# A change to a kernel

A Trainium2 kernel in raw Bass. Each change is traced through the code before it is run; then its result is given, and at the end why.

## The inputs

From the reference program:

~~~python
D_MODEL = 1024
BATCH = 1
SEQ = 256
DEPTH = 1
MEM_TOKENS = 256
EPS = 1e-6
MLA_HEADS = 8
MLA_NOPE = 64
MLA_ROPE = 32
MLA_V = 64
MLA_Q_RANK = 256
MLA_KV_RANK = 128
ROPE_BASE = 10000.0
Q_BLOCK = 128
HY_WIDTH = D_MODEL - MLA_HEADS * MLA_V
HY_ORDER = 2
HY_DIRS = 2
HY_BANDS = 16
HY_EMB = 1 + 2 * HY_BANDS
HY_FFN = 64
HY_TARGET = 1e-2
HY_FAST_PCT = 0.3
HY_SLOW_PCT = 1.5
OFF_Q = 0
OFF_KV = OFF_Q + MLA_Q_RANK
OFF_KR = OFF_KV + MLA_KV_RANK
OFF_HY = OFF_KR + MLA_ROPE
IN_COLS = OFF_HY + 3 * HY_WIDTH
MEM_HEADS = 4
MEM_HEAD_DIM = D_MODEL // MEM_HEADS
N_GROUPS = 4
EXPERTS_PER_GROUP = 8
TOP_K_IN_GROUP = 2
D_EXPERT = 256
D_MIX = D_MODEL
D_LRU = D_MIX // 2
D_ATTN = D_MIX - D_LRU
N_LRU_BLOCKS = 8
LRU_BLOCK = D_LRU // N_LRU_BLOCKS
CONV_WIDTH = 4
LRU_C = 8.0
N_HEADS = 8
HEAD_DIM = D_ATTN // N_HEADS
MOBA_BLOCK = 256
MOBA_TOPK = 3
Q_CHUNK = 32
REL_BUCKETS = 32
REL_MAX_DIST = 128
N_EXPERTS = N_GROUPS * EXPERTS_PER_GROUP
EXPERT_TOPK = 2
MOE_ROWS = 128
N_MOD = 6
def setup_inputs(seed=0):
    out = dict(first_inputs(seed))
    for name, value in second_inputs(seed + 1).items():
        if name != "x":
            out[name + "_2"] = value
    return out
def setup_inputs(seed=0):
    import zlib
    import numpy as np
    out = dict(_drawn_inputs(seed))
    spreads = {}
    factors = {'q_norm_g': 2.975,
     'hy_freq': 5.737,
     'attn_out_g': 3.166,
     'hy_out_g': 2.954,
     'cross_norm_g': 8.0,
     'mem_norm_g': 5.685,
     'ffn_norm_g': 3.702,
     'b_route_group': 7.656,
     'b_route_expert': 4.25,
     'final_norm_g': 20.798,
     'b_ada_2': 3.617,
     'conv_b_2': 8.0,
     'w_gate_a_2': 3.259,
     'b_gate_a_2': 64.0,
     'b_gate_x_2': 23.312,
     'rel_bias_2': 2.814,
     'norm_lru_g_2': 94.589,
     'norm_attn_g_2': 79.118,
     'ln1_b_2': 2.69,
     'b_router_group_2': 38.42,
     'b_router_expert_2': 60.756,
     'ln2_b_2': 2.76}
    for name, (base, spread) in spreads.items():
        noise = np.random.default_rng([zlib.crc32(name.encode()), seed]).standard_normal(out[name].shape)
        drawn = base * np.exp(spread * noise) if base else spread * noise
        out[name] = __import__('jax').numpy.asarray(drawn.astype(out[name].dtype))
    for name, factor in factors.items():
        out[name] = (out[name] * factor).astype(out[name].dtype)
    return out
~~~

## The kernel

This version passes the check below. Parts that the changes do not touch are left out, as marked.

~~~python
from contextlib import ExitStack
import concourse.bass as bass
import numpy as np
from concourse import mybir
F32 = mybir.dt.float32
F32R = mybir.dt.float32r
I32 = mybir.dt.int32
ALU = mybir.AluOpType
ACT = mybir.ActivationFunctionType
AXX = mybir.AxisListType.X
P = 128
S = 256
D = 1024
KD = D // P
TT = S // P
H1, NOPE, ROPE, VD = 8, 64, 32, 64
QR, KVR = 256, 128
LAT = QR + KVR + ROPE
HW = 512
ORDER = 2
EMB, FFN = 33, 64
XH, XHD = 4, 256
# ... lines 23 to 27 left out
SORTED = NPAIR + WIN
NX = NPAIR // WIN
RING = 4
SLOT = 3 * KD * FE
EPS1, EPS2 = 1e-6, 1e-5
ALPHA = float(2.0 ** 0.25)
LRU_C = 8.0
# ... lines 35 to 51 left out
NCOL = _n
# ... lines 53 to 58 left out
NTAB = _n
def _tables():
# ... lines 61 to 85 left out
    scale = (NOPE + ROPE) ** -0.5
# ... lines 87 to 102 left out
    filt = np.concatenate([split(sinm), split(cos0)], 1).astype(f)
# ... lines 104 to 107 left out
    feat = np.zeros((P, S), f)
    feat[:EMB] = z
# ... lines 110 to 114 left out
    onehot = np.zeros((P, 2 * S), f)
    onehot[bucket, np.arange(2 * S)] = 1
    return t, dft, filt, feat, onehot
UNITS = [("filt", 2048 + 2048 + 512 + 256 + 256 + 64 + 64), ("lat", KD * LAT), ("hy0", KD * HW), ("hy1", KD * HW), ("hy2", KD * HW),
# ... lines 119 to 121 left out
                           "ada8", "ada9")]
UNITS1 = len(UNITS)
UNITS2 = [(n, 4096) for n in ("win0", "ada10", "ada11", "win2", "win3", "win1", "win4", "wp0", "wp1")]
PLACE = {n: i for i, (n, _) in enumerate(UNITS)}
MOE_AT = [UNITS1, UNITS1 + NE + len(UNITS2)]
# ... lines 127 to 134 stand in the diff
    STAGES += ([(f"ada{_h}", 1)] if _h < 6 else []) + [(f"pT{_h}", 1)] \
        + ([(f"adac{_h}", 1)] if _h < 6 else []) + ([(f"sc{_h + 2}", 1)] if _h + 2 < H1 else []) + [(f"pv{_h}", 1)]
    if _h == 2:
        STAGES += [("cv0", 2)]
    if _h == 5:
        STAGES += [("zs1", 4)]
STAGES += [("cv1", 2), ("memT", 4), ("mk", 4), ("mv", 4), ("mixT", 4), ("wo", 4), ("cT", 4), ("mq", 4),
           ("xs0", 1), ("xs1", 1)]
for _h in range(XH):
    STAGES += ([(f"ada{6 + _h}", 1)] if _h < 2 else []) + [(f"xT{_h}", 1)] \
        + ([(f"adac{6 + _h}", 1)] if _h < 2 else []) + ([(f"xs{_h + 2}", 1)] if _h + 2 < XH else []) + [(f"xv{_h}", 1)]
STAGES += [("mo", 4)]
# ... lines 147 to 150 left out
STAGES += _moe_stages(1)
STAGES += [("ada10", 1), ("ada11", 1)]
# ... lines 153 to 191 left out
def two_blocks(nc, A, out):
    ctx = ExitStack()
    with ctx:
# ... lines 195 to 197 left out
        def sem(name):
            if name not in made:
                made[name] = ctx.enter_context(nc.semaphore(name))
            return made[name]
        tab = sb("tab", [P, NTAB])
        col = sb("col", [P, NCOL])
        X = sb("X", [P, TT, D])
# ... lines 205 to 210 left out
        mod = sb("mod", [P, 48])
        cm = sb("cm", [P, KD, 32])
        AR = 17408
        with ExitStack() as again:
            def twice(name, shape):
                return again.enter_context(nc.sbuf_tensor(name, shape, F32))
            ring = twice("ring", [P, RING, SLOT])
# ... lines 218 to 222 left out
        bank = [ctx.enter_context(nc.psum_tensor(f"bank{i}", [P, 512], F32)) for i in range(8)]
        bias_rows = nc.dram_tensor("bias_rows", (H1, 2 * S), F32, kind="Internal").ap()
        def three(ap, a):
            return ap.rearrange("p (a b) -> p a b", a=a)
        HT = three(HTf[:, :], KD)
        XN = three(XNf[:, :], TT)
        def T(name, rows=P):
            return tab[0:rows, TAB_AT[name]:TAB_AT[name] + dict(TABS)[name]]
        def C(name, k=0, w=1, rows=P):
            return col[0:rows, COL_AT[name] + k:COL_AT[name] + k + w]
# ... lines 233 to 236 left out
            assert used["st"] <= 352
            return st[:, used["st"] - n:used["st"]]
        def area(at, n):
            assert at + n <= AR
            return arena[:, at:at + n]
# ... lines 242 to 248 stand in the diff
        k_c0 = [area(6144 + 2560 * n, 512) for n in range(ORDER)]
        filt_f, filt_b = area(6656, 512), area(7168, 512)
        env = three(area(7680, 1024), 2)
        hytok = area(9216, 3072).rearrange("p (t w c) -> p t w c", t=TT, w=3)
        Z = hytok[:, :, 2, :]
# ... lines 254 to 257 left out
        arg, turn = area(13568, 256), area(13824, 256)
        lat = three(area(14336, TT * LAT), TT)
        latTb = three(area(15360, 1024), 4)
        h1, h2 = area(16384, 256), area(16640, 256)
# ... lines 262 to 268 left out
        low_x, low_m = three(XNf[:, :], KD), three(area(12288, 2048), KD)
        QX, oT = three(area(0, 2048), KD), three(area(2048, 2048), KD)
        xsT, ysT = three(area(0, KD * SORTED), KD), three(area(KD * SORTED, KD * SORTED), KD)
        at = 2 * KD * SORTED
# ... lines 273 to 302 left out
        def take(pe, stage, j=0):
            b, use = place(stage, j)
            assert use == taken[b], (stage, j, taken)
            taken[b] += 1
            if use:
                pe.wait_ge(sem(f"bank_free{b}"), use)
            return bank[b]
        def full(last, stage, j=0):
            last.then_inc(sem(f"bank_full{place(stage, j)[0]}"), 1)
        def got(eng, stage, j=0):
            b, use = place(stage, j)
            eng.wait_ge(sem(f"bank_full{b}"), use + 1)
            return bank[b]
# ... lines 316 to 320 left out
        def expert_banks(b):
            base = place(f"yTa{b}", 0)[0]
            at = [bank[(base + i) % 8] for i in range(6)]
            return at[4], at[5], at[0:2], at[2:4]
        def slot(i):
            return i % RING
        def arrived(eng, name):
            i = PLACE[name]
            eng.wait_ge(sem(f"slot_full{slot(i)}"), 16 * (i // RING + 1))
            return ring[:, slot(i), :]
        def vacated(sp, i):
# ... lines 332 to 334 left out
            for b, m in enumerate(MOE_AT):
                if m <= prev < m + NE:
                    sp.wait_ge(sem(f"down_done{b + 1}"), prev - m + 1)
# ... lines 338 to 341 left out
            sp.wait_ge(sem(f"bank_full{b}"), use + 1)
# ... lines 343 to 351 left out
        def high(act, name, chunks):
            arrived(act, name)
            for c in chunks:
                if c >= 2:
                    if name in ("wp0", "wp1") and c == 3:
                        got(act, f"wpa{name[2]}", 1)
                    else:
                        act.wait_ge(sem("w_used"), 2 * SPLIT.index(name) + c - 1 - (name == "wp1"))
                w, h = part_at(name, c)
                nc.scalar.activation(R(h), w, ACT.Copy).then_inc(sem("w_high"), 1)
        def low(dve, name, chunks):
            for c in chunks:
                dve.wait_ge(sem("w_high"), chunks_to(name, c))
                w, h = part_at(name, c)
                nc.vector.tensor_tensor(R(w), w, R(h), ALU.subtract).then_inc(sem("w_low"), 1)
        def ada_sum(i):
            return ring[:, slot(PLACE[f"ada{i}"]), 4096:4608]
        ssq_x, rstd_x = stat(2), stat(2)
# ... lines 370 to 384 left out
        sp_l, sp8 = stat(28), stat(4)
        sp8n = stat(4)
# ... lines 387 to 403 left out
        def _(sp):
            def load(i, src, width):
                vacated(sp, i)
                sp.dma_start(ring[:, slot(i), 0:width], src).then_inc(sem(f"slot_full{slot(i)}"), 16)
            def experts(b):
# ... lines 409 to 414 left out
                with sp.Fori(RING, NE - RING + 1, RING) as e0:
                    for r in range(RING):
                        s = slot(base + r)
                        src = w[bass.ds(e0 + r, 1)].rearrange("a p f -> p (a f)")
                        sp.wait_ge(sem(f"gu_done{b + 1}"), e0 + (r - RING + 1))
                        sp.dma_start(ring[:, s, 0:GU], src[:, 0:GU]).then_inc(sem(f"slot_full{s}"), 16)
                        sp.wait_ge(sem(f"down_done{b + 1}"), e0 + (r - RING + 1))
                        sp.dma_start(ring[:, s, GU:SLOT], src[:, GU:SLOT]).then_inc(sem(f"slot_down{r}"), 16)
                s = slot(base)
                sp.wait_ge(sem("routed"), b + 1)
                n = sp.value_load(tabi[0:1, 48:49], min_val=0, max_val=NX - 1)
                sp.wait_ge(sem(f"down_done{b + 1}"), NE - RING + 1)
                with sp.If(n > 0):
                    with sp.Fori(0, n) as j:
                        e = sp.value_load(tabi[0:1, bass.ds(40 + j, 1)], min_val=0, max_val=NE - 1)
                        sp.wait_ge(sem(f"extra_down{b + 1}"), j + 1)
                        sp.dma_start(ring[:, s, :], w[bass.ds(e, 1)].rearrange("a p f -> p (a f)")
# ... lines 432 to 445 stand in the diff
                                 ).then_inc(sem("skip"), 16)
            n = experts(0)
            for i, (name, width) in enumerate(UNITS2):
                if slot(MOE_AT[0] + NE + i) == slot(MOE_AT[0]) and i < RING:
                    sp.wait_ge(sem("extra_down1"), n + 1)
                load(MOE_AT[0] + NE + i, A[name], width)
            experts(1)
            sp.wait_ge(sem("stored"), 16 * TT)
        @block.tensor
        def _(pe):
            mm, tr = nc.tensor.matmul, nc.tensor.transpose
            def transposed(stage, src, n, ready_sem):
                ps = [take(pe, stage, j) for j in range(n // 2)]
# ... lines 459 to 465 left out
            def banks_of(stage):
                return [(stage, j) for j in range(4)]
# ... lines 468 to 475 left out
            def token_out(stage, units, x, x_low, src, banks=((0, 1), (2, 3)), between=lambda c: None):
                for name, js in zip(units, banks):
                    cols = dict(UNITS + UNITS2)[name] // KD
                    for c in range(CHUNKS):
                        if c == 0:
                            ps = [take(pe, stage, j) for j in js]
                        ready(pe, *src[c])
                        pe.wait_ge(sem("w_low"), chunks_to(name, c))
                        wl, wh = part_at(name, c)
                        for a in range(2):
                            k = 2 * c + a
                            for t in range(TT):
                                tok = slice(t * P, (t + 1) * P)
                                last = three_pass(ps[t][:, 0:cols], ((x[:, k, tok], x_low[:, k, tok]), (wh[:, a, :], wl[:, a, :])),
                                                  k == 0, k == KD - 1)
                                if k == KD - 1:
                                    full(last, stage, js[t])
                        if c < 2:
                            last.then_inc(sem("w_used"), 1)
                        between(c)
            def channel_out(stage, units, x, x_low, src):
                for u, name in enumerate(units):
                    ps = [take(pe, stage, 2 * u + i) for i in range(2)]
                    for c in range(CHUNKS):
                        channel_chunk(stage, u, name, c, ps, x, x_low, src)
            def channel_chunk(stage, u, name, c, ps, x, x_low, src):
# ... lines 502 to 504 left out
                for a in range(2):
                    k = 2 * c + a
                    for i in range(4):
# ... lines 508 to 511 left out
                        if k == KD - 1 and i % 2:
                            full(last, stage, 2 * u + i // 2)
                if c < 2:
                    last.then_inc(sem("w_used"), 1)
            fw = ring[:, slot(PLACE["filt"]), :]
            w3, sin_m, cos_0 = fw[:, 0:2048], three(fw[:, 4096:4608], TT), three(fw[:, 4608:4864], TT)
            feat, fw1, fw2 = fw[0:EMB, 4864:5120], fw[0:EMB, 5120:5184], fw[0:FFN, 5184:5248]
# ... lines 519 to 527 stand in the diff
                for t in range(TT):
                    ps = take(pe, f"hyT{third}", t)
                    for i in range(4):
                        last = tr(ps[:, i * P:(i + 1) * P], conv_t[:, i, t * P:(t + 1) * P], ident)
                    full(last, f"hyT{third}", t)
            def filters(n):
                pe.wait_ge(sem("sine"), 2)
                pe.wait_ge(sem("h2_one"), 1)
                for t in range(TT):
                    for d in range(2):
                        ps = take(pe, f"f3_{n}", 2 * t + d)
                        c = (2 * n + d) * HW
                        full(mm(ps[:, :], h2[0:FFN + 1, t * P:(t + 1) * P], w3[0:FFN + 1, c:c + HW],
# ... lines 541 to 548 stand in the diff
                    for t in range(TT):
                        last = mm(ps[:, :], m[:, t, :], src[:, t, :], start=t == 0, stop=t == TT - 1)
                    full(last, f"sp{n}", j)
            def z_spectrum(n):
                if n == 0:
# ... lines 554 to 557 left out
                for f in range(TT):
                    for j, m in ((2 * f, fwd_c), (2 * f + 1, fwd_s)):
                        ps = take(pe, f"zs{n}", j)
                        for t in range(TT):
                            last = mm(ps[:, :], m[:, t, f * P:(f + 1) * P], Z[:, t, :], start=t == 0, stop=t == TT - 1)
                        full(last, f"zs{n}", j)
            def convolve(n):
                pe.wait_ge(sem("product"), TT * (n + 1))
                for t in range(TT):
                    ps = take(pe, f"cv{n}", t)
                    for f in range(TT):
                        mm(ps[:, :], inv_c[:, f, t * P:(t + 1) * P], spec_r[:, f, :], start=f == 0, stop=False)
                        last = mm(ps[:, :], inv_s[:, f, t * P:(t + 1) * P], spec_i[:, f, :],
                                  start=False, stop=f == TT - 1)
                    full(last, f"cv{n}", t)
            def ada(i):
                w = three(arrived(pe, f"ada{i}")[:, 0:4096], KD)
                ps = take(pe, f"ada{i}")
                for k in range(KD):
                    g = 32 * (k % 4)
                    last = mm(ps[g:g + 32, :], cm[:, k, :], w[:, k, :], start=k < 4, stop=k >= 4)
                full(last, f"ada{i}")
            def ada_col(i):
                ready(pe, f"ada{i}")
                ps = take(pe, f"adac{i}")
# ... lines 583 to 597 stand in the diff
            for j, srcs in ((0, (lat[:, :, 0:P], lat[:, :, P:QR])), (1, (lat[:, :, QR:QR + KVR], krb))):
                ps = take(pe, "latT", j)
                for a, src in enumerate(srcs):
                    for t in range(TT):
                        last = tr(ps[:, a * S + t * P:a * S + (t + 1) * P], src[:, t, :], ident)
                full(last, "latT", j)
            channel_out("hy2", ["hy2"], HT, low_x, banks_of("hT"))
            hyena_tok(1)
            w = arrived(pe, "mla")
            wq, wk, wv = three(w[:, 0:2048], 2), w[:, 2048:2560], w[:, 2560:3072]
            for j in range(2):
                ready(pe, "latT", j)
            for j in range(4):
                ps = take(pe, "uq", j)
# ... lines 612 to 648 left out
            pe.wait_ge(sem("cm"), 1)
# ... lines 650 to 712 left out
            def moe(b):
# ... lines 714 to 786 left out
                def step(e, r, count, first=()):
# ... lines 788 to 792 left out
                    pe.wait_ge(sem(f"slot_full{slot(base + r)}"), count)
# ... lines 794 to 823 left out
                down(ring[:, slot(base + NE - 1), :]).then_inc(sem(f"down_done{b}"), 1)
# ... lines 825 to 1001 left out
        def _(act):
            A_ = nc.scalar.activation
            steps = [0]
            def link(ins):
                steps[0] += 1
                ins.then_inc(sem("act_step"), 1)
                act.wait_ge(sem("act_step"), steps[0])
# ... lines 1009 to 1018 left out
            def channel_evac(stage, dst, n, scale, bias=None, even=0):
                for j in range(even, n, 2):
                    ps = got(act, stage, j)
                    for a in range(2):
                        k = 2 * j + a
                        src = ps[:, a * S:(a + 1) * S]
                        if scale is None:
                            last = A_(dst[:, k, :], src, ACT.Copy)
                        elif bias is None:
                            last = A_(dst[:, k, :], src, ACT.Copy, scale=scale(k))
# ... lines 1029 to 1048 stand in the diff
                for j in range(2):
                    ps = got(act, f"hy{third}", j)
                    for a in range(2):
# ... lines 1052 to 1059 stand in the diff
                            act.wait_ge(sem("parts"), i - 1)
                        c = (2 * n + d) * HW
                        A_(env[:, i % 2, :], dec[:, c:c + HW], ACT.Exp, scale=T("negt")[:, t:t + 1]
                           ).then_inc(sem("env"), 1)
            def high_evac(stage, dst, n, scale, bias=None):
                for j in range(n):
                    ps = got(act, stage, j)
                    for a in range(2):
                        k = 2 * j + a
                        src = ps[:, a * S:(a + 1) * S]
                        if scale is None:
                            last = A_(R(dst[:, k, :]), src, ACT.Copy)
                        elif bias is None:
                            last = A_(R(dst[:, k, :]), src, ACT.Copy, scale=scale(k))
                        else:
                            last = A_(R(dst[:, k, :]), src, ACT.Identity, scale=scale(k), bias=bias(k))
                    last.then_inc(sem("x_high"), 1)
            def copies(stage, dsts):
                for j, dst in enumerate(dsts):
                    ps = got(act, stage, j)
                    free(A_(dst, ps[:, :], ACT.Copy), stage, j)
            def spectra(n):
                copies(f"sp{n}", [k_c[n][:, 0, :], k_c[n][:, 1, :], k_s[n][:, 0, :], k_s[n][:, 1, :], k_c0[n]])
# ... lines 1083 to 1105 stand in the diff
            hyena_conv(1)
            ps = got(act, "latT", 0)
            A_(latTb[:, 0, :], ps[:, 0:S], ACT.Copy, scale=C("q_norm_g", 0))
            free(A_(latTb[:, 1, :], ps[:, S:2 * S], ACT.Copy, scale=C("q_norm_g", 1)), "latT", 0)
            ps = got(act, "latT", 1)
            A_(latTb[:, 2, :], ps[:, 0:S], ACT.Copy, scale=C("kv_norm_g"))
            free(A_(latTb[:, 3, :], ps[:, S:2 * S], ACT.Copy), "latT", 1)
            high(act, "hy2", (2, 3))
            copies("hyT1", [hytok[:, t, 1, :] for t in range(TT)])
            hyena_conv(2)
# ... lines 1116 to 1132 left out
            act.dma_start(XN, A["mem"].rearrange("(t p) d -> p t d", p=P)).then_inc(sem("mem_in"), 16)
# ... lines 1134 to 1170 left out
            for h in range(XH):
# ... lines 1172 to 1175 left out
                for t in range(TT):
                    last = A_(prob[:, h % 2, t, :], ps[:, t * S:(t + 1) * S], ACT.Exp, bias=xmax[:, h, t:t + 1],
                              scale=float(XHD ** -0.5), accum_out=xsum[:, h, t:t + 1])
# ... lines 1179 to 1196 left out
            def moe(b):
# ... lines 1198 to 1204 left out
                for t in range(TT):
                    A_(R(xn_high[:, t, :]), XN[:, t, :], ACT.Copy).then_inc(sem("xn_high"), 1)
                act.wait_ge(sem("g_diff"), b)
                A_(gex, cand4, ACT.Exp).then_inc(sem("g_exp"), 1)
# ... lines 1209 to 1211 left out
                A_(ex2, m2, ACT.Exp).then_inc(sem("e_exp"), 1)
# ... lines 1213 to 1234 left out
                def silu(e):
                    act.wait_ge(sem(f"gsum{b}"), e + 1)
                    A_(sg, gu_sum[:, 0:2 * WIN], ACT.Silu).then_inc(sem(f"silu{b}"), 1)
# ... lines 1238 to 1262 left out
                with act.If(n > 0):
                    with act.Fori(0, n) as j:
# ... lines 1265 to 1267 left out
                        A_(sg, gu_sum[:, 0:2 * WIN], ACT.Silu).then_inc(sem(f"extra_s{b}"), 1)
# ... lines 1269 to 1272 left out
                for j in range(8):
                    ps = got(act, (f"yTa{b}", f"yTb{b}")[j // 4], j % 4)
                    A_(R(ytok[:, j // 2, (j % 2) * 512:(j % 2 + 1) * 512]), ps[:, :], ACT.Copy,
                       scale=pair_w[:, j // 2:j // 2 + 1]).then_inc(sem("x_high"), 1)
# ... lines 1277 to 1290 left out
            A_(dev_f, eps_f, ACT.Sqrt, scale=float(1 / (EPS2 * ALPHA ** 2))).then_inc(sem("dev"), 1)
# ... lines 1292 to 1295 left out
            act.wait_ge(sem("mod"), 1)
# ... lines 1297 to 1308 left out
            for j in range(2):
                ps = got(act, "xl", j)
                for a in range(2):
                    i = 2 * j + a
                    A_(xc[:, i, :], ps[:, a * S:(a + 1) * S], ACT.Identity, scale=C("conv_w_2", 12 + i),
                       bias=C("conv_b_2", i)).then_inc(sem("last_tap"), 1)
# ... lines 1315 to 1324 left out
            act.wait_ge(sem("lam"), 1)
# ... lines 1326 to 1334 left out
            A_(th[:, :, :], th[:, :, :], ACT.Sqrt).then_inc(sem("mult"), 1)
# ... lines 1336 to 1344 left out
            def attention_out(i):
# ... lines 1346 to 1349 left out
                A_(R(aoT[:, i, :]), ps[:, 0:S], ACT.Copy, scale=C("norm_attn_g_2", i)).then_inc(sem("x_high"), 1)
# ... lines 1351 to 1355 left out
            for h in range(H1):
# ... lines 1357 to 1366 left out
                if h == 3:
                    copies("g1r", [g1row[:, 0:512], g1row[:, 512:1024]])
                    act.wait_ge(sem("lru_out"), 1)
                    for i in range(4):
                        A_(R(loT[:, i, :]), hh[:, i, :], ACT.Copy, scale=C("norm_lru_g_2", i)).then_inc(sem("lo_g"), 1)
# ... lines 1372 to 1377 left out
                if h == 6:
                    high(act, "wp0", (3,))
                    act.wait_ge(sem("zeros"), 1)
# ... lines 1381 to 1396 left out
            A_(dev_n[2][:, 0:1], ssq_z, ACT.Sqrt, scale=1.0 / D, bias=eps_2).then_inc(sem("dev"), 1)
# ... lines 1398 to 1402 left out
        def _(dve):
            V = nc.vector
            steps = [0]
            def link(ins):
                steps[0] += 1
                ins.then_inc(sem("dve_step"), 1)
                dve.wait_ge(sem("dve_step"), steps[0])
# ... lines 1410 to 1413 left out
            def normalised(tag, src, dst, rstd, done):
                dve.wait_ge(sem("roots"), upto(ROOTS, tag))
                for t in range(TT):
                    V.tensor_scalar(dst(t), src(t), rstd[:, t:t + 1], None, ALU.mult).then_inc(sem("normed"), 1)
                norm_done(done)
# ... lines 1419 to 1439 left out
            def low_evac(stage, hi, dst, n, scale, bias=None, early=True):
                if not early:
                    got(dve, stage, n - 1)
                for j in (range(n) if isinstance(n, int) else n):
                    x_highs[0] += 1
                    ps = got(dve, stage, j)
                    dve.wait_ge(sem("x_high"), x_highs[0])
                    for a in range(2):
                        k = 2 * j + a
                        src = ps[:, a * S:(a + 1) * S]
                        if scale is None:
                            last = V.tensor_tensor(R(dst[:, k, :]), src, R(hi[:, k, :]), ALU.subtract)
                        elif bias is None:
                            last = V.scalar_tensor_tensor(out=R(dst[:, k, :]), in0=src, scalar=scale(k), in1=R(hi[:, k, :]),
                                                          op0=ALU.mult, op1=ALU.subtract)
                        else:
                            link(V.tensor_scalar(dst[:, k, :], src, scale(k), bias(k), ALU.mult, ALU.add))
                            last = V.tensor_tensor(R(dst[:, k, :]), dst[:, k, :], R(hi[:, k, :]), ALU.subtract)
                    free(last, stage, j)
            def sine_argument(stage, bias, freq):
                ps = got(dve, stage)
                y, n = arg[0:FFN, :], turn[0:FFN, :]
                free(V.tensor_scalar(y, ps[0:FFN, 0:S], C(bias, 0, 1, FFN), freq, ALU.add, ALU.mult), stage)
                ready(dve, stage)
                link(V.tensor_scalar(n, y, float(1 / TWO_PI), MAGIC, ALU.mult, ALU.add))
                link(V.tensor_scalar(n, n, MAGIC, None, ALU.subtract))
# ... lines 1466 to 1494 stand in the diff
                    free(V.tensor_copy(lat[:, t, :], ps[:, 0:LAT]), "lat", t)
                    ready(dve, "lat", t)
                dve.wait_ge(sem("zeros"), 1)
                kr, kc, ks = lat[:, :, QR + KVR:LAT], three(T("kcos"), TT), three(T("ksin"), TT)
                hf = ROPE // 2
                link(V.tensor_tensor(krb[:, :, 64:96], kr, kc, ALU.mult))
                link(V.tensor_tensor(krb[:, :, 96:96 + hf], kr[:, :, hf:ROPE], ks[:, :, 0:hf], ALU.mult))
                link(V.tensor_tensor(krb[:, :, 96 + hf:128], kr[:, :, 0:hf], ks[:, :, hf:ROPE], ALU.mult))
                link(V.tensor_tensor(krb[:, :, 64:96], krb[:, :, 64:96], krb[:, :, 96:128], ALU.add))
                V.tensor_copy(krb[:, :, 96:128], krb[:, :, 64:96]).then_inc(sem("lat_n"), 1)
            def modulation(i):
                ps = got(dve, f"adac{i}")
                m = mod[:, 4 * i:4 * i + 4]
                free(V.tensor_tensor(m, ps[:, 0:4], C("b_ada_2", 4 * i, 4), ALU.add), f"adac{i}")
            def outer_taps(third):
                for j in range(2):
                    ps = got(dve, f"hy{third}", j)
                    for a in range(2):
                        i = 4 * third + 2 * j + a
                        u, c = ps[:, a * S:(a + 1) * S], conv_t[:, 2 * j + a, :]
                        dve.wait_ge(sem("mid_tap"), 4 * third + 2 * j + 2)
                        link(V.scalar_tensor_tensor(out=c[:, 1:S], in0=u[:, 0:S - 1], scalar=C("hy_conv_w", i),
                                                    in1=c[:, 1:S], op0=ALU.mult, op1=ALU.add))
# ... lines 1518 to 1527 stand in the diff
                    dve.wait_ge(sem("env"), i + 1)
                    ps = got(dve, f"f3_{n}", 2 * t)
                    free(V.tensor_tensor(filt_f, ps[:, :], env[:, 0, :], ALU.mult), f"f3_{n}", 2 * t)
                    ps = got(dve, f"f3_{n}", 2 * t + 1)
                    dve.wait_ge(sem("env"), i + 2)
                    free(V.scalar_tensor_tensor(out=filt_b, in0=ps[:, :], scalar=T("tmask")[:, t:t + 1],
# ... lines 1534 to 1551 stand in the diff
                V.tensor_scalar(lat[:, t, 0:QR], lat[:, t, 0:QR], rstd_l[:, t:t + 1], None, ALU.mult)
                last = V.tensor_scalar(lat[:, t, QR:QR + KVR], lat[:, t, QR:QR + KVR], rstd_l[:, 2 + t:3 + t],
                                       None, ALU.mult)
                last.then_inc(sem("lat_n"), 1)
            low(dve, "hy2", (0, 1))
            outer_taps(1)
            low(dve, "hy2", (2, 3))
            outer_taps(2)
            qtab = T("qtab").unsqueeze(1).broadcast_to([P, 2, S])
# ... lines 1561 to 1563 left out
            ready(dve, "latT", 1)
# ... lines 1565 to 1685 left out
            def moe(b):
# ... lines 1687 to 1698 left out
                dve.wait_ge(sem("zeros"), 3)
# ... lines 1700 to 1718 left out
                V.tensor_tensor(m2, i2, m1, ALU.subtract).then_inc(sem("e_diff"), 1)
# ... lines 1720 to 1742 left out
                for t in range(TT):
                    link(V.tensor_scalar(R(sel[:, t, :]), iota, pos1[:, t:t + 1], None, ALU.is_equal))
                    V.scalar_tensor_tensor(out=R(sel[:, t, :]), in0=iota, scalar=pos2[:, t:t + 1], in1=R(sel[:, t, :]),
                                           op0=ALU.is_equal, op1=ALU.add).then_inc(sem(f"sel{b}"), 1)
# ... lines 1747 to 1752 left out
                if b == 1:
# ... lines 1754 to 1756 left out
                    V.tensor_scalar(mod[:, 32:40], mod[:, 32:40], 1.0, None, ALU.add).then_inc(sem("mod"), 1)
                if b == 2:
                    V.tensor_tensor(diag2, ident.unsqueeze(1).broadcast_to([P, KD, P]),
                                    mod[:, 40:48].unsqueeze(2).broadcast_to([P, KD, P]), ALU.mult).then_inc(sem("diag2"), 1)
# ... lines 1761 to 1892 left out
            def gained(j):
# ... lines 1894 to 1897 left out
                V.tensor_tensor(X[:, j // 2, cols], ps[:, :], ROW[:, cols], ALU.mult).then_inc(sem("f_gain"), 1)
# ... lines 1899 to 1907 left out
            def block2_start(t):
                dve.wait_ge(sem("dev"), t + 1)
                link(V.reciprocal(rstd_n[0][:, t:t + 1], dev_u[:, t:t + 1]))
                V.tensor_scalar(XN[:, t, :], X[:, t, :], mv_[0][:, t, 0:1], rstd_n[0][:, t:t + 1],
                                ALU.subtract, ALU.mult).then_inc(sem("normed"), 1)
# ... lines 1913 to 1970 left out
            dve.wait_ge(sem("mult"), 1)
# ... lines 1972 to 2090 left out
            V.tensor_scalar(XN[:, 0, :], X[:, 0, :], mean_z, rstd_n[2][:, 0:1], ALU.add, ALU.mult).then_inc(sem("normed"), 1)
# ... lines 2092 to 2094 left out
            V.tensor_scalar(XN[:, 1, :], X[:, 1, :], mv_[2][:, 1, 0:1], rstd_n[2][:, 1:2],
                            ALU.subtract, ALU.mult).then_inc(sem("normed"), 1)
# ... lines 2097 to 2126 left out
        def _(pool):
            G_ = nc.gpsimd
            steps = [0]
            def link(ins):
                steps[0] += 1
                ins.then_inc(sem("pool_step"), 1)
                pool.wait_ge(sem("pool_step"), steps[0])
# ... lines 2134 to 2138 left out
            def root(waits, sums, out_, width, eps, done):
# ... lines 2140 to 2149 left out
            G_.memset(h2[64:65, :], 1.0).then_inc(sem("h2_one"), 1)
            pool.wait_ge(sem("h2_one"), 1)
            for n, m in enumerate((krb[:, :, :], cm[:, :, :], zero32)):
                G_.memset(m, 0.0).then_inc(sem("zeros"), 1)
                pool.wait_ge(sem("zeros"), n + 1)
            pool.dma_start(wr[:, 0, :], A["wr"]).then_inc(sem("wr"), 16)
# ... lines 2156 to 2161 left out
            pool.dma_start(wr[:, 1, :], A["wr_2"]).then_inc(sem("wr"), 16)
# ... lines 2163 to 2182 left out
            pool.dma_start(oneh, A["onehot"]).then_inc(sem("onehot"), 16)
            pool.dma_start(relb[0:BUCKETS, :], A["rel_bias_2"]).then_inc(sem("onehot"), 16)
# ... lines 2185 to 2187 left out
            pool.dma_start(ROW[:, 0:1024], A["gates_w"]).then_inc(sem("gates_w"), 16)
# ... lines 2189 to 2203 left out
            for t in range(TT):
                pool.wait_ge(sem("x_end"), t + 1)
                pool.dma_start(out[t * P:(t + 1) * P, :], X[:, t, :]).then_inc(sem("stored"), 16)
# ... lines 2207 to 2222 left out
def _arrays(i):
    t, dft, filt, feat, onehot = _tables()
# ... lines 2225 to 2237 left out
    a["lat"] = _ktiles(w_in[:, :LAT])
# ... lines 2239 to 2281 left out
~~~

## The check

Each version is built for the chip and then run in the instruction-level simulator with its race detector on. The run must end, and the outputs must be finite and agree with the reference within bounds. A version can fail by a data race, a semaphore race, a deadlock, NaN or inf, wrong values, a read of memory that it has not written, or a refusal by the build. The simulator fills memory that was never written with NaN and refuses most reads of bytes that still belong to an earlier tile.

## Change 1, to the kernel above

~~~diff
--- before.py
+++ after.py
@@ -127,8 +127,8 @@
 PLACE.update({n: UNITS1 + NE + i for i, (n, _) in enumerate(UNITS2)})
 GU = 2 * KD * FE
 FEAT = S + 2 * FFN
-STAGES = [("f1", 1), ("f2", 1), ("f3_0", 4), ("hT", 4), ("sp0", 5), ("f3_1", 4), ("lat", 2), ("sp1", 5),
-          ("hy0", 2), ("hy1", 2), ("hyT0", 2), ("latT", 2), ("hy2", 2), ("hyT1", 2),
+STAGES = [("f1", 1), ("hT", 4), ("lat", 2), ("f2", 1), ("f3_0", 4), ("f3_1", 4), ("hy0", 2), ("sp0", 5), ("sp1", 5),
+          ("hy1", 2), ("hyT0", 2), ("latT", 2), ("hy2", 2), ("hyT1", 2),
           ("uq", 4), ("uk", 4), ("uv", 2), ("hyT2", 2), ("zs0", 4)]
 STAGES += [("sc0", 1), ("sc1", 1)]
 for _h in range(H1):
@@ -242,7 +242,8 @@
         dft = area(0, 2048)
         fwd_c, fwd_s = three(dft[:, 0:512], TT), three(dft[:, 512:1024], TT)
         inv_c, inv_s = three(dft[:, 1024:1536], TT), three(dft[:, 1536:2048], TT)
-        even, odd = three(area(2048, 1024), TT), three(area(3072, 1024), TT)
+        even = [three(area(a, 1024), TT) for a in (2048, 9216)]
+        odd = [three(area(a, 1024), TT) for a in (3072, 10240)]
         spec_r, spec_i = three(area(2048, 1024), TT), three(area(3072, 1024), TT)
         k_c = [three(area(4096 + 2560 * n, 1024), TT) for n in range(ORDER)]
         k_s = [three(area(5120 + 2560 * n, 1024), TT) for n in range(ORDER)]
@@ -432,14 +433,17 @@
                                      ).then_inc(sem(f"extra_w{b + 1}"), 16)
                 return n
             at = dict(UNITS)["filt"] - FEAT
-            sp.dma_start(ring[:, slot(0), at:at + FEAT], A["filt"][:, at:at + FEAT]).then_inc(sem("feat"), 16)
-            sp.dma_start(col[:, :], A["col"]).then_inc(sem("tab"), 16)
-            sp.dma_start(tab[:, :], A["tab"]).then_inc(sem("tab"), 16)
-            sp.dma_start(ring[:, slot(0), 0:at], A["filt"][:, 0:at]).then_inc(sem(f"slot_full{slot(0)}"), 16)
             for t in range(TT):
                 sp.dma_start(X[:, t, :], A["x"][t * P:(t + 1) * P, :]).then_inc(sem(f"x_in{t}"), 16)
+            sp.dma_start(tab[:, 0:P], A["tab"][:, 0:P]).then_inc(sem("tab"), 16)
+            sp.dma_start(col[:, :], A["col"]).then_inc(sem("tab"), 16)
+            sp.dma_start(ring[:, slot(0), at:at + FEAT], A["filt"][:, at:at + FEAT]).then_inc(sem("feat"), 16)
+            load(PLACE["lat"], A["lat"], dict(UNITS)["lat"])
+            sp.wait_ge(sem("tab"), 32)
+            sp.dma_start(tab[:, P:NTAB], A["tab"][:, P:NTAB]).then_inc(sem("tab"), 16)
+            sp.dma_start(ring[:, slot(0), 0:at], A["filt"][:, 0:at]).then_inc(sem(f"slot_full{slot(0)}"), 16)
             sp.dma_start(dft, A["dft"]).then_inc(sem("dft"), 16)
-            for i, (name, width) in list(enumerate(UNITS))[1:]:
+            for i, (name, width) in list(enumerate(UNITS))[2:]:
                 load(i, A[name], width)
                 if name == "hy0":
                     sp.dma_start(ROW[:, 1024:2048], bass.AP(A["hy_skip"].tensor, 0, [[0, P], [1, ORDER * HW]])
@@ -519,9 +523,11 @@
             pe.wait_ge(sem("feat"), 16)
             ps = take(pe, "f1")
             full(mm(ps[0:FFN, 0:S], fw1, feat, start=True, stop=True), "f1")
-            pe.wait_ge(sem("sine"), 1)
-            ps = take(pe, "f2")
-            full(mm(ps[0:FFN, 0:S], fw2, h1[0:FFN, :], start=True, stop=True), "f2")
+            def second_layer(c):
+                if c == 1:
+                    pe.wait_ge(sem("sine"), 1)
+                    ps = take(pe, "f2")
+                    full(mm(ps[0:FFN, 0:S], fw2, h1[0:FFN, :], start=True, stop=True), "f2")
             def hyena_tok(third):
                 for j in range(2):
                     ready(pe, f"hy{third}", j)
@@ -541,8 +547,8 @@
                                 start=True, stop=True), f"f3_{n}", 2 * t + d)
             def filter_spectra(n):
                 pe.wait_ge(sem("parts"), 2 * TT * (n + 1))
-                cases = [(fwd_c[:, :, 0:P], even), (fwd_c[:, :, P:S], even), (sin_m[:, :, 0:P], odd),
-                         (sin_m[:, :, P:S], odd), (cos_0, even)]
+                cases = [(fwd_c[:, :, 0:P], even[n]), (fwd_c[:, :, P:S], even[n]), (sin_m[:, :, 0:P], odd[n]),
+                         (sin_m[:, :, P:S], odd[n]), (cos_0, even[n])]
                 pe.wait_ge(sem("dft"), 16)
                 for j, (m, src) in enumerate(cases):
                     ps = take(pe, f"sp{n}", j)
@@ -583,15 +589,16 @@
                 for c in range(4):
                     last = mm(ps[:, c:c + 1], ada_sum(i)[:, c * P:(c + 1) * P], ones[:, 0:1], start=True, stop=True)
                 full(last, f"adac{i}")
-            arrived(pe, "filt")
-            filters(0)
             pe.wait_ge(sem("tab"), 32)
             transposed("hT", XN, KD, "xn_x")
+            token_out("lat", ["lat"], HT, low_x, banks_of("hT"), between=second_layer)
+            arrived(pe, "filt")
+            pe.wait_ge(sem("tab"), 48)
+            filters(0)
+            filters(1)
+            channel_out("hy0", ["hy0"], HT, low_x, banks_of("hT"))
             filter_spectra(0)
-            filters(1)
-            token_out("lat", ["lat"], HT, low_x, banks_of("hT"))
             filter_spectra(1)
-            channel_out("hy0", ["hy0"], HT, low_x, banks_of("hT"))
             channel_out("hy1", ["hy1"], HT, low_x, banks_of("hT"))
             hyena_tok(0)
             pe.wait_ge(sem("lat_n"), 3)
@@ -1029,20 +1036,9 @@
                         else:
                             last = A_(dst[:, k, :], src, ACT.Identity, scale=scale(k), bias=bias(k))
                     free(last, stage, j)
-            act.wait_ge(sem("tab"), 32)
-            A_(mod[:, 0:8], C("c_2", 0, 8), ACT.Silu).then_inc(sem("silu_c"), 1)
             lam = C("lru_lambda_2", 0, 4)
             spa, spy = sp_l[:, 0:4], sp_l[:, 4:8]
-            link(A_(spa, lam, ACT.Abs))
-            A_(spy, spa, ACT.Exp, scale=-1.0).then_inc(sem("lam_exp"), 1)
-            act.wait_ge(sem("lam_one"), 1)
-            A_(sp_l[:, 12:16], sp_l[:, 8:12], ACT.Ln).then_inc(sem("lam_ln"), 1)
-            act.wait_ge(sem("arg"), 1)
-            A_(h1[0:FFN, :], arg[0:FFN, :], ACT.Sin).then_inc(sem("sine"), 1)
-            act.wait_ge(sem("arg"), 2)
-            A_(h2[0:FFN, :], arg[0:FFN, :], ACT.Sin).then_inc(sem("sine"), 1)
-            dec = arrived(act, "filt")[:, 2048:4096]
-            link(A_(dec, dec, ACT.Abs))
+            dec = ring[:, slot(PLACE["filt"]), 2048:4096]
             def hyena_conv(third):
                 if third:
                     got(act, f"hyT{third - 1}", 1)
@@ -1052,8 +1048,8 @@
                         i = 4 * third + 2 * j + a
                         A_(conv_t[:, 2 * j + a, :], ps[:, a * S:(a + 1) * S], ACT.Identity,
                            scale=C("hy_conv_w", 12 + i), bias=C("hy_conv_b", i)).then_inc(sem("mid_tap"), 1)
-            def decays(n):
-                for t in range(TT):
+            def decays(n, ts):
+                for t in ts:
                     for d in range(2):
                         i = 4 * n + 2 * t + d
                         if i >= 2:
@@ -1083,23 +1079,37 @@
             def ada_evac(i):
                 ps = got(act, f"ada{i}")
                 free(A_(ada_sum(i), ps[:, :], ACT.Copy), f"ada{i}")
-            decays(0)
             squares("x", lambda t: X[:, t, :], lambda t: XN[:, t, :], ssq_x,
                     lambda t: act.wait_ge(sem(f"x_in{t}"), 16))
+            act.wait_ge(sem("tab"), 32)
             high_evac("hT", HT, 4, lambda k: C("mix_norm_g", k))
             high(act, "lat", (0, 1))
-            spectra(0)
-            decays(1)
+            act.wait_ge(sem("arg"), 1)
+            A_(h1[0:FFN, :], arg[0:FFN, :], ACT.Sin).then_inc(sem("sine"), 1)
             high(act, "lat", (2, 3))
+            arrived(act, "filt")
+            link(A_(dec, dec, ACT.Abs))
+            act.wait_ge(sem("arg"), 2)
+            A_(h2[0:FFN, :], arg[0:FFN, :], ACT.Sin).then_inc(sem("sine"), 1)
+            act.wait_ge(sem("tab"), 48)
+            decays(0, (0,))
+            high(act, "hy0", (0, 1))
+            decays(0, (1,))
+            high(act, "hy0", (2, 3))
+            decays(1, range(TT))
+            link(A_(spa, lam, ACT.Abs))
+            A_(spy, spa, ACT.Exp, scale=-1.0).then_inc(sem("lam_exp"), 1)
             for t in range(TT):
                 ready(act, "lat", t)
                 square(latTb[:, 0, :], lat[:, t, 0:QR], ssq_l[:, t:t + 1])
                 square(latTb[:, 1, 0:KVR], lat[:, t, QR:QR + KVR], ssq_l[:, 2 + t:3 + t])
-            high(act, "hy0", (0, 1))
+            hyena_conv(0)
+            high(act, "hy1", (0, 1))
+            spectra(0)
+            A_(mod[:, 0:8], C("c_2", 0, 8), ACT.Silu).then_inc(sem("silu_c"), 1)
+            act.wait_ge(sem("lam_one"), 1)
+            A_(sp_l[:, 12:16], sp_l[:, 8:12], ACT.Ln).then_inc(sem("lam_ln"), 1)
             spectra(1)
-            high(act, "hy0", (2, 3))
-            high(act, "hy1", (0, 1))
-            hyena_conv(0)
             high(act, "hy1", (2, 3))
             copies("hyT0", [hytok[:, t, 0, :] for t in range(TT)])
             high(act, "hy2", (0, 1))
@@ -1466,29 +1476,21 @@
                 link(V.scalar_tensor_tensor(out=y, in0=n, scalar=-PI_HI, in1=y, op0=ALU.mult, op1=ALU.add))
                 link(V.scalar_tensor_tensor(out=y, in0=n, scalar=-PI_LO, in1=y, op0=ALU.mult, op1=ALU.add))
                 V.tensor_scalar(y, y, PI_IN, -PI_IN, ALU.min, ALU.max).then_inc(sem("arg"), 1)
-            dve.wait_ge(sem("tab"), 32)
-            sine_argument("f1", "hy_b1", C("hy_freq", 0, 1, FFN))
-            dve.wait_ge(sem("lam_exp"), 1)
             spy, one_y, ln_y, den, is0, ratio = [sp_l[:, 4 * i:4 * i + 4] for i in range(1, 7)]
-            V.tensor_scalar(one_y, spy, 1.0, None, ALU.add).then_inc(sem("lam_one"), 1)
-            dve.wait_ge(sem("silu_c"), 1)
-            dve.wait_ge(sem("zeros"), 2)
-            V.tensor_copy(cm[:, :, 0:1], mod[:, 0:8].unsqueeze(2)).then_inc(sem("cm"), 1)
-            dve.wait_ge(sem("cm"), 1)
-            sine_argument("f2", "hy_b2", C("hy_freq", 1, 1, FFN))
-            dve.wait_ge(sem("lam_one"), 1)
-            link(V.tensor_scalar(den, one_y, 1.0, None, ALU.subtract))
-            link(V.tensor_scalar(is0, den, 0.0, None, ALU.is_equal))
-            link(V.tensor_tensor(den, den, is0, ALU.add))
-            link(V.reciprocal(ratio, den))
-            dve.wait_ge(sem("lam_ln"), 1)
-            link(V.tensor_tensor(den, ln_y, is0, ALU.add))
-            link(V.tensor_tensor(ratio, ratio, den, ALU.mult))
-            link(V.tensor_tensor(ratio, ratio, spy, ALU.mult))
-            link(V.tensor_scalar(den, C("lru_lambda_2", 0, 4), -1.0, 0.0, ALU.mult, ALU.max))
-            link(V.tensor_tensor(ratio, ratio, den, ALU.add))
-            link(V.tensor_scalar(sp8, ratio, LRU_C, None, ALU.mult))
-            V.tensor_scalar(sp8n, ratio, -LRU_C, None, ALU.mult).then_inc(sem("lam"), 1)
+            def lru_scale():
+                dve.wait_ge(sem("lam_one"), 1)
+                link(V.tensor_scalar(den, one_y, 1.0, None, ALU.subtract))
+                link(V.tensor_scalar(is0, den, 0.0, None, ALU.is_equal))
+                link(V.tensor_tensor(den, den, is0, ALU.add))
+                link(V.reciprocal(ratio, den))
+                dve.wait_ge(sem("lam_ln"), 1)
+                link(V.tensor_tensor(den, ln_y, is0, ALU.add))
+                link(V.tensor_tensor(ratio, ratio, den, ALU.mult))
+                link(V.tensor_tensor(ratio, ratio, spy, ALU.mult))
+                link(V.tensor_scalar(den, C("lru_lambda_2", 0, 4), -1.0, 0.0, ALU.mult, ALU.max))
+                link(V.tensor_tensor(ratio, ratio, den, ALU.add))
+                link(V.tensor_scalar(sp8, ratio, LRU_C, None, ALU.mult))
+                V.tensor_scalar(sp8n, ratio, -LRU_C, None, ALU.mult).then_inc(sem("lam"), 1)
             def latents():
                 for t in range(TT):
                     ps = got(dve, "lat", t)
@@ -1518,10 +1520,8 @@
                         last = V.scalar_tensor_tensor(out=c[:, 0:S - 1], in0=u[:, 1:S], scalar=C("hy_conv_w", 24 + i),
                                                       in1=c[:, 0:S - 1], op0=ALU.mult, op1=ALU.add)
                     free(last, f"hy{third}", j)
-            def filter_parts(n):
-                for t in range(TT):
-                    if n:
-                        got(dve, "sp0", 4)
+            def filter_parts(n, ts):
+                for t in ts:
                     i = 4 * n + 2 * t
                     if i:
                         dve.wait_ge(sem("parts"), i)
@@ -1534,18 +1534,29 @@
                                                 in1=env[:, 1, :], op0=ALU.mult, op1=ALU.mult), f"f3_{n}", 2 * t + 1)
                     ready(dve, f"f3_{n}", 2 * t)
                     ready(dve, f"f3_{n}", 2 * t + 1)
-                    V.tensor_tensor(even[:, t, :], filt_f, filt_b, ALU.add).then_inc(sem("parts"), 1)
-                    V.tensor_tensor(odd[:, t, :], filt_f, filt_b, ALU.subtract).then_inc(sem("parts"), 1)
-            filter_parts(0)
+                    V.tensor_tensor(even[n][:, t, :], filt_f, filt_b, ALU.add).then_inc(sem("parts"), 1)
+                    V.tensor_tensor(odd[n][:, t, :], filt_f, filt_b, ALU.subtract).then_inc(sem("parts"), 1)
             normalised("x", lambda t: X[:, t, :], lambda t: XN[:, t, :], rstd_x, "xn_x")
+            dve.wait_ge(sem("tab"), 32)
+            sine_argument("f1", "hy_b1", C("hy_freq", 0, 1, FFN))
             low_evac("hT", HT, low_x, 4, lambda k: C("mix_norm_g", k), early=False)
-            low(dve, "lat", (0, 1))
-            filter_parts(1)
-            low(dve, "lat", (2, 3))
+            low(dve, "lat", (0, 1, 2, 3))
+            sine_argument("f2", "hy_b2", C("hy_freq", 1, 1, FFN))
+            dve.wait_ge(sem("tab"), 48)
+            filter_parts(0, (0,))
+            low(dve, "hy0", (0, 1))
+            filter_parts(0, (1,))
             latents()
-            low(dve, "hy0", (0, 1, 2, 3))
+            low(dve, "hy0", (2, 3))
+            filter_parts(1, range(TT))
+            outer_taps(0)
             low(dve, "hy1", (0, 1))
-            outer_taps(0)
+            dve.wait_ge(sem("lam_exp"), 1)
+            V.tensor_scalar(one_y, spy, 1.0, None, ALU.add).then_inc(sem("lam_one"), 1)
+            dve.wait_ge(sem("silu_c"), 1)
+            dve.wait_ge(sem("zeros"), 2)
+            V.tensor_copy(cm[:, :, 0:1], mod[:, 0:8].unsqueeze(2)).then_inc(sem("cm"), 1)
+            lru_scale()
             low(dve, "hy1", (2, 3))
             dve.wait_ge(sem("roots"), upto(ROOTS, "lkv"))
             for t in range(TT):
~~~

### Trace

1. The diff, hunk by hunk.
   - `STAGES` is reordered: f1, hT, lat, f2, f3_0, f3_1, hy0, sp0, sp1, hy1. The bank count is unchanged.
   - `even`/`odd` become one pair per filter. The second pair lies at arena 9216 and 10240.
   - SP loads x first, then `tab[:, 0:P]`, `col`, feat, lat; it waits for tab 32, then loads the rest of tab, filt and dft. The loop starts at unit 2.
   - PE runs f2 inside the lat loop (`second_layer`), indexes even/odd by `n`, and reorders the main sequence with a wait on tab 48.
   - ACT moves Silu, Abs, Exp, Ln, both Sin and `dec` Abs; `decays` takes `ts`.
   - DVE moves the sine arguments and lambda work into later places, drops `got(dve, "sp0", 4)` and the wait on `cm`, and splits `filter_parts`.

2. Banks. Handed out in turn over 8 banks: f1 in 0, hT in 1-4, lat in 5-6, f2 in 7, f3_0 in 0-3, f3_1 in 4-7, hy0 in 0-1, sp0 in 2-6, sp1 in 7,0,1,2,3, hy1 in 4-5, hyT0 in 6-7. `take` asserts `use == taken[b]`, so PE order matters per bank. PE takes f1, hT, lat (at c == 0), f2 (after c == 1), f3_0, f3_1, hy0, sp0, sp1, hy1: the same order. The moved stages total 33 takes either way (1+1+4+4+5+4+2+5+5+2), so later stages keep their banks. The helper `place` itself is left out; cyclic placement agrees with its uses.

3. Does the f2 matmul disturb the open lat accumulation? It writes bank 7, while lat holds 5 and 6. The Trainium skill's PSUM page says a starting matmul clears bits only in its own bank and quadrants, so lat's sums survive.

4. Start-up cycle? ACT squares wait on `x_in`; DVE `normalised` waits on roots. The pool's root code is left out. PE issues f1 on feat, then transposes after tab 32 and xn_x. DVE does f1's argument, then `low_evac`. ACT evacuates hT and splits lat chunks 0 and 1, then waits for arg 1, which DVE gives before `low_evac`; DVE needs only f1's full bank and col. Sin gives sine 1, then ACT wants w_used 1 and 2 for chunks 2 and 3. PE raises w_used to 2 before `between(1)` waits for sine 1, already given by ACT. DVE lows all four chunks, then f2's argument. No cycle.

5. Reuse of `arg`: can DVE overwrite it while Sin reads it for h1? `sine_argument("f2")` waits for f2's full bank. PE issued f2 after `pe.wait_ge(sem("sine"), 1)`, raised by Sin completing. Ordered.

6. Middle trips. ACT waits tab 48, computes env 0 and 1, splits hy0 (0,1). DVE takes filter 0, t=0: env 1 and 2, banks 0 and 1, parts 2. ACT i=2 wants parts 1, i=3 wants parts 2: both reached. DVE lows hy0 (0,1), takes t=1 to parts 4, then `latents()`, which frees banks 5 and 6 for f3_1. PE `filters(1)` uses banks 4 (hT 3 freed), 5, 6, and 7 (f2 freed), then hy0 in banks 0 and 1, freed by filter 0, t=0. ACT hy0 chunk 2 wants w_used 2*1+1 = 3, given by PE's hy0 chunk 0, whose lows are already made. DVE's low of (2,3) follows. The chain proceeds.

7. Last trips. ACT decays i=4..7 want parts 3,4,5,6; DVE gives 6 after filter 1, t=0, and 8 after t=1. sp0 needs banks 2,3 (f3_0) and 4,5,6 (f3_1), all freed there. sp1 needs 7 (f3_1 3), 0 and 1 (hy0, freed by `outer_taps(0)`), 2 and 3 (sp0 0 and 1, freed by `spectra(0)`). ACT does `hyena_conv(0)` before both spectra, so mid_tap arrives first. Then hy1's banks 4 and 5 come from sp0's evacuation.

8. Lambda handshake: ACT raises lam_exp, later Silu raises silu_c, then ACT waits for lam_one. DVE waits lam_exp, raises lam_one, waits silu_c, makes cm, then waits lam_ln inside `lru_scale`. ACT's Ln needs only lam_one. Before that DVE needs low hy1 (0,1), split by ACT before `spectra(0)`. Acyclic. The removed DVE wait on `cm` protected no printed DVE read of cm; PE keeps `pe.wait_ge(sem("cm"), 1)`.

9. The new even/odd pair covers 9216..11264, inside hytok's 9216..12288. The first hytok writer is ACT `copies("hyT0", ...)`, after `spectra(1)`, which waited on all five sp1 banks; PE's reads were done. env (7680), filt_f and filt_b (6656, 7168) end before. Lines 254 to 257 are left out; nothing printed places another live tile there. Since pair 0 is no longer rewritten, the dropped `got(dve, "sp0", 4)` guards nothing.

10. `spectra(1)` writes 6656..9216 over filt_f, filt_b and env. PE starts sp1 only after parts 8, past every DVE read of them. Closed by `pe.wait_ge(sem("parts"), 2 * TT * (n + 1))`.

11. The split table. Do readers reach beyond column 128 before tab 48? PE transposes use ident, which must occupy the first P columns; the table's order is left out. negt follows ACT's wait 48; tmask and kcos follow DVE's wait 48; bias and frequency values come from col, covered by 32. Could 32 be met by a partial mix? SP itself waits for 32 before issuing the third transfer, so only the first two transfers, in full, meet it. The DMA page's warning on shared semaphores is thereby met.

12. Ring. lat is unit 1 and loaded once, since the loop starts at index 2. `dec` is a plain view, first read after `arrived(act, "filt")`, and the Abs is linked. hy2 reuses slot 0; the printed end of `vacated` waits for a full bank. The stage table for it is left out; sp1 remains filt's last reader.

13. PSUM collisions: hT reads by DVE wait for x_high; outer taps wait for mid_tap 2 and 4, both ACT reads of that bank done. latTb scratch (15360..16384) misses h1 and h2 at 16384 and 16640. low_x overwrites XN only after all hT banks are full (`early=False`).

14. Weighing. The riskiest access is the second even/odd pair beneath hytok, closed by `spectra(1)` standing before `copies("hyT0", ...)` on ACT. What is left rests on unprinted table order and pool code. The semaphore chains and bank turns all close, so the version is expected to pass.

Verdict before the run: it passes the check (chance of passing: 86 in 100).

### Result

The version passed the check. It also gave the right result on a Trainium2 chip.

## Why change 1 passed

A near version deadlocked:

~~~text
DeadlockException: Deadlock detected!
simulate(): machine quiescent with 31 timeline(s) still parked — deadlock:
  core 0 I-4133: parked on SemWait { wait: SyncWait { sync_type: semaphore, id: 145, ant_name: Some("parts"), wait_mode: sem_ge_imm, wait_value: Some(1), wait_reg: None }, receive_overhead_ns: 8 }
  core 0 I-477: parked on SemWait { wait: SyncWait { sync_type: semaphore, id: 142, ant_name: Some("bank_free5"), wait_mode: sem_ge_imm, wait_value: Some(1), wait_reg: None }, receive_overhead_ns: 29 }
[cut]
~~~

From that version to this one:

~~~diff
--- before.py
+++ after.py
@@ -1049,6 +1049,6 @@
                         A_(conv_t[:, 2 * j + a, :], ps[:, a * S:(a + 1) * S], ACT.Identity,
                            scale=C("hy_conv_w", 12 + i), bias=C("hy_conv_b", i)).then_inc(sem("mid_tap"), 1)
-            def decays(n):
-                for t in range(TT):
+            def decays(n, ts):
+                for t in ts:
                     for d in range(2):
                         i = 4 * n + 2 * t + d
@@ -1093,7 +1093,9 @@
             A_(h2[0:FFN, :], arg[0:FFN, :], ACT.Sin).then_inc(sem("sine"), 1)
             act.wait_ge(sem("tab"), 48)
-            decays(0)
+            decays(0, (0,))
             high(act, "hy0", (0, 1))
-            decays(1)
+            decays(0, (1,))
+            high(act, "hy0", (2, 3))
+            decays(1, range(TT))
             link(A_(spa, lam, ACT.Abs))
             A_(spy, spa, ACT.Exp, scale=-1.0).then_inc(sem("lam_exp"), 1)
@@ -1102,5 +1104,4 @@
                 square(latTb[:, 0, :], lat[:, t, 0:QR], ssq_l[:, t:t + 1])
                 square(latTb[:, 1, 0:KVR], lat[:, t, QR:QR + KVR], ssq_l[:, 2 + t:3 + t])
-            high(act, "hy0", (2, 3))
             hyena_conv(0)
             high(act, "hy1", (0, 1))
@@ -1520,6 +1521,6 @@
                                                       in1=c[:, 0:S - 1], op0=ALU.mult, op1=ALU.add)
                     free(last, f"hy{third}", j)
-            def filter_parts(n):
-                for t in range(TT):
+            def filter_parts(n, ts):
+                for t in ts:
                     i = 4 * n + 2 * t
                     if i:
@@ -1542,10 +1543,11 @@
             low(dve, "lat", (0, 1, 2, 3))
             sine_argument("f2", "hy_b2", C("hy_freq", 1, 1, FFN))
+            dve.wait_ge(sem("tab"), 48)
+            filter_parts(0, (0,))
             low(dve, "hy0", (0, 1))
-            dve.wait_ge(sem("tab"), 48)
-            filter_parts(0)
+            filter_parts(0, (1,))
             latents()
             low(dve, "hy0", (2, 3))
-            filter_parts(1)
+            filter_parts(1, range(TT))
             outer_taps(0)
             low(dve, "hy1", (0, 1))
~~~

The tight place is the lockstep between ACT and DVE over `env` and the hy0 weight halves. `env` has two slots, so `decays` waits `act.wait_ge(sem("parts"), i - 1)` from i = 2 on. Parts come from DVE's `filter_parts`, and DVE's `low` waits for `w_high` from ACT's `high`. Each split must therefore stand on ACT ahead of any wait for parts that DVE gives only after its `low` of that split.

In the near version ACT ran `decays(0)` before `high(act, "hy0", (0, 1))`, while DVE ran `low(dve, "hy0", (0, 1))` before `filter_parts(0)`. At i = 2 ACT wanted parts 1, which DVE could not give before ACT's split. The message shows `parts` at value 1; among the printed waits only that one asks for 1. The `bank_free5` wait is likely PE's second f3_1 take, since bank 5 is freed by `latents()`, which DVE never reached.

Here `decays(0, (0,))` precedes the split, and DVE runs `filter_parts(0, (0,))` before its `low`, so parts reach 2.

The near order held a second cycle (not run): `decays(1)` at i = 6 wants parts 5, while DVE, at 4, waits in `low(dve, "hy0", (2, 3))` for a split placed after `decays(1)`. Moving `high(act, "hy0", (2, 3))` before `decays(1, range(TT))` removes it. The rule comes from the code.

The trace in hindsight. The forecast was right. Steps 6 and 7 decided it: they walk the parts, split and bank order that the near version broke.

Step 2 is false in "33 takes": the moved stages take 1+4+2+1+4+4+2+5+5+2 = 30; its sum counts a 5 where a 2 belongs. The bank turns it lists are right.

Step 4 is false in "already given by ACT": Sin is issued after the splits of chunks 0 and 1, and nothing printed puts it before PE's wait. No cycle follows, because Sin needs only arg 1.

Steps 2, 4, 9, 11 and 12 lean on left-out lines: `place`, the pool's roots, the remaining arena areas, the table order and `vacated`. The simulator pass settles these for that run, and the chip run gave the right result.

To carry over. When work on two in-order engines that feed each other through a two-slot buffer and a second handshake is reordered, walk both program orders with the semaphore values at each wait; each wait's increment must stand ahead of anything that depends on that wait.
